# Two attention layers with product-key expert feed-forward layers

A Trainium2 kernel in raw Bass, and a series of changes to it. Each change is traced through the code, then its result is given.

The kernel runs two attention layers over a 16-row meta tile and two 128-row tiles, each followed by a feed-forward layer that picks experts by product keys. SP streams weight blocks through six buffers. Pool gathers expert rows by index into sixteen ring slots, eight for the u table and eight for the v table. For 33 groups of 16 picks, DVE multiplies each u row with the token row and sums it, ACT applies GELU and builds diagonal matrices, and PE sums the weighted v rows, all but the last group's four `TAIL` rows, in PSUM banks 6 and 7, while attention and projection steps fill the gaps of the same loop. Explicit semaphores order the engines, among them `s_ld`, `s_dots` and `s_vused` for the ring and `s_ev` and `s_S` for PSUM evictions.

## The inputs

The reference program's inputs, by name, type and shape:

~~~text
x: float32 [1, 256, 1024]
meta_tokens: float32 [16, 1024]
a_norm: float32 [1, 1024]
a_w_in: float32 [1, 1024, 1860]
a_q_norm: float32 [1, 128]
a_k_norm: float32 [1, 128]
a_w_o: float32 [1, 1024, 1024]
kv_norm: float32 [1024]
kv_w: float32 [1024, 512]
b_norm: float32 [1, 1024]
b_w_q: float32 [1, 1024, 1024]
b_w_o: float32 [1, 1024, 1024]
ffn_norm: float32 [2, 1024]
peer_w_q: float32 [2, 1024, 2048]
peer_subkeys: float32 [2, 2, 128, 128]
peer_u: float32 [2, 16384, 1024]
peer_v: float32 [2, 16384, 1024]
~~~

## The kernel

This version passes the check below. Parts that the changes do not touch are left out, as marked.

~~~python
from contextlib import ExitStack
import concourse.bass as bass
from concourse import mybir
F32 = mybir.dt.float32
U32 = mybir.dt.uint32
ALU = mybir.AluOpType
ACT = mybir.ActivationFunctionType
AX = mybir.AxisListType
P = 128
D = 1024
KC = D // P
META = 16
TILES = 3
NT = [META, P, P]
OFF = [0, META, META + P]
T = META + 2 * P
KEYS = [META, META + P, T]
HEADS = 8
KV = 2
GROUP = HEADS // KV
IDX_HEADS = 4
TOPK = 64
Q_COLS = HEADS * 128
A_COLS = 1860
EXPERTS = 16384
NKEYS = 128
SEL = 16
GT = 16
SCALE = 128.0 ** -0.5
IDX_SCALE = 1.0 / 16.0
EPS = 1e-6
NEG = -1.0e30
MASKED = -3.0e38
TAKEN = -3.4e38
TAKEN_BELOW = -3.2e38
WB = 6
RING = 8
LAG = 13
TAIL = (9, 11, 13, 15)
XC = META + P
class Chain:
    def __init__(self, eng, sem):
        self.eng, self.sem, self.n = eng, sem, 0
    def mark(self, ins):
        self.n += 1
        ins.then_inc(self.sem, 1)
    def need(self):
        self.eng.wait_ge(self.sem, self.n)
    def do(self, ins):
        self.mark(ins)
        self.need()
def build(nc, x, meta, a_norm, a_w_in, a_q_norm, a_k_norm, a_w_o, kv_norm, kv_w, b_norm, b_w_q, b_w_o,
# ... lines 53 to 55 left out
    with ExitStack() as ctx:
        def sb(name, cols, dt=F32, rows=P):
            return ctx.enter_context(nc.sbuf_tensor(name, [rows, cols], dt))
        def sem(name):
            return ctx.enter_context(nc.semaphore(name))
        bank = ctx.enter_context(nc.psum_tensor("banks", [P, 8, 512], F32))
# ... lines 62 to 75 left out
        QT = qt_t[:, :].rearrange("p (s m n) -> p s m n", s=2, n=XC)
        qm_t = sb("meta_queries_T", 2 * P)
        QM = qm_t[:, :].rearrange("p (c m) -> p c m", c=2)
# ... lines 79 to 81 left out
        XR = xr_t[:, :].rearrange("p (i d) -> p i d", d=D)
        dg_t = sb("diagonals", 16 * P)
        DG = dg_t[:, :].rearrange("p (k m) -> p k m", m=P)
        l_t = sb("logits", GROUP * T)
        L = l_t[:, :].rearrange("p (h k) -> p h k", k=T)
# ... lines 87 to 89 left out
        SC, WK = e_t[:, 0:T], e_t[:, T:2 * T]
# ... lines 91 to 95 left out
        PT = pt_t[:, :].rearrange("p (j m) -> p j m", m=512)
        TMP = pt_t[:, 0:1280]
# ... lines 98 to 100 left out
        PJ = {1: s_t[:, 0:1920], 0: xr_t[:, 0:1920], 2: re_t[:, 256:2176]}
        PJ = {(i, part): a for i, a in PJ.items() for part in ("x", "k", "qa", "qb")}
        PJ[0, "q"], PJ[2, "q"], PJ[2, "k"] = xr_t[:, 0:Q_COLS], xr_t[:, 2 * D:2 * D + Q_COLS], s_t[:, D:D + 1280]
        PJ = {k: a.rearrange("p (b d) -> p b d", d=P) for k, a in PJ.items()}
        JUNK, JUNKQ, TMPX = DG[:, 0:8, :], DG[:, 8:16, :], dg_t[:, D:D + 160]
        XH = sb("x_norm", D)
        grow = sb("ffn_gain_row", D)
        V_t = sb("values", TILES * 256)
        V = V_t[:, :].rearrange("p (i d) -> p i d", d=256)
# ... lines 110 to 115 left out
        WI = WI_t[:, :].rearrange("p (i h) -> p i h", i=TILES)
        BIAS = sb("bias", T)
        BIAS0 = sb("bias_T0", META)
        LATER = sb("later", T + 1)
        rope_t = sb("rope", TILES * 48)
        RO = rope_t[:, :].rearrange("p (i c) -> p i c", c=48)
# ... lines 122 to 131 left out
        XS = sb("select_tokens", P)
        XSEL = sb("tokens_of_rows", META)
# ... lines 134 to 143 left out
        OH = sb("one_hot", 2 * 256)
        id_f = sb("id_f", 3 * SEL)
        IDS = [sb(f"ids{p}", SEL, U32) for p in range(4)]
        nb0 = sb("minus_best", 1)
        GE = sb("gate_exp", SEL)
        GS = sb("gate_sum", 2)
        GA = [sb(f"gates{p}", SEL) for p in range(4)]
        DOT = [sb(f"dots{p}", SEL) for p in range(2)]
        GL = sb("gelu", SEL)
        AV = [sb(f"activations{p}", SEL) for p in range(2)]
        SSQ = sb("sum_squares", 11)
        MS = sb("mean_squares", 11)
        RT = sb("roots", 11)
        RS = sb("rstd", 11)
        nt_ = sb("newton", 1)
        hs = sb("head_sums", 40)
        hs0 = sb("head_sums0", 40)
        red = sb("reductions", 24)
        m8 = sb("max8", 8)
        s_x = [sem(f"s_x{i}") for i in range(TILES)]
        s_small = sem("s_small")
        s_rope = sem("s_rope")
        s_win = [sem(f"s_win{c}") for c in range(8)]
        s_wb = [sem(f"s_wb{k}") for k in range(WB)]
        s_wbu = sem("s_wbu")
        s_wqu = sem("s_wqu")
        s_h0 = sem("s_h0")
        s_h0s = sem("s_h0s")
        s_h0S = sem("s_h0S")
# ... lines 173 to 207 left out
        s_probb = sem("s_probb")
        s_PTp = sem("s_PTp")
        s_PT = sem("s_PT")
        s_PTd = sem("s_PTd")
        s_pv = sem("s_pv")
        s_oT = sem("s_oT")
        s_wo = sem("s_wo")
        s_res = sem("s_res")
        s_ld = [sem(f"s_ld{k}") for k in range(16)]
        s_xr = sem("s_xr")
        s_xr0 = sem("s_xr0")
        s_xp = sem("s_xp")
        s_s = sem("s_s")
        s_S = sem("s_S")
        s_best = sem("s_best")
        s_gexp = sem("s_gexp")
        s_ids = sem("s_ids")
        s_dots = sem("s_dots")
        s_gelu = sem("s_gelu")
# ... lines 227 to 233 left out
        NORM = {("a", 1): 0, ("a", 0): 1, ("a", 2): 2, ("f0", 1): 3, ("f0", 0): 4, ("f0", 2): 5,
                ("b", 0): 6, ("b", 1): 7, ("f1", 1): 8, ("b", 2): 9, ("f1", 2): 10}
        XTC = [2, 4, 6, 8, 10, 12, 14, 18, 20, 24, 26]
        GAIN = {"a": 0, "kv": 1, "b": 2, "f0": 3, "f1": 4}
        PARTS = {p: n + 1 for n, p in enumerate(((1, "x"), (0, "x"), (0, "k"), (1, "k"), (1, "qa"), (1, "qb"),
                                                 (2, "x"), (2, "k"), (2, "q"), (0, "q")))}
        EVICTED = {p: n + 1 for n, p in enumerate(((1, "x"), (0, "x"), (1, "qa"), (1, "qb"), (2, "x"), (2, "q"), (0, "q")))}
        COPIED = {0: 1, 1: 2, 2: 3}
        NORMED = {p: n + 1 for n, p in enumerate(((0, "k"), (1, "k"), (1, "qa"), (1, "qb"), (2, "k"), (2, "q"), (0, "q")))}
        INDEXED = {1: 1, 0: 2, 2: 3}
        TURNED = {p: n + 1 for n, p in enumerate(("x", "k", (1, "qa"), (1, "qb"), (2, "x"), (2, "k"), (2, "q"), (0, "q")))}
        WITH_Q = {(1, "qa"): 1, (1, "qb"): 2, (2, "q"): 3, (0, "q"): 4}
        KEPT = {"x": 1, "k": 2, (2, "x"): 3, (2, "k"): 4}
        ATT = {(0, 1): 0, (0, 0): 1, (0, 2): 2, (1, 1): 3, (1, 2): 4}
        STEPS = {(0, 1): 0, (0, 2): 24, (1, 1): 48, (1, 2): 84}
        WO_FIRST = (0, 1, 4, 5, 2, 3, 6, 7)
        STREAM = [("a_wo", m) for m in WO_FIRST] + [("pq0", m) for m in range(16)] + \
# ... lines 251 to 253 left out
        EVENTS = {}
# ... lines 255 to 258 left out
        SCORES = {}
# ... lines 260 to 262 left out
        WO_CHUNK = {(0, 1): 0, (0, 2): 2, (1, 1): 4, (1, 2): 6}
        PBANK = {(1, "x"): 3, (0, "x"): 7, (0, "k"): 6, (1, "k"): 2, (1, "qa"): 0, (1, "qb"): 1, (2, "x"): 7, (2, "k"): 7,
                 (2, "q"): 6, (0, "q"): 6}
        PCOLS = {"x": (1536, A_COLS), "k": (1024, 1536), "qa": (0, 512), "qb": (512, 1024)}
        def turn_bank(l, i, g, j):
            return 2 - 2 * g + j if (l, i) == (0, 1) else (0, 4, 5)[j]
        def pv_bank(l, i, g):
            return 4 if (l, i) == (0, 1) else 3
        def logit_banks(l, i, g):
            n, keys = NT[i], KEYS[i]
            if (l, i) == (0, 1):
                return bank[:n, 2 - 2 * g:4 - 2 * g, :].rearrange("p b (t k) -> p (b t) k", k=256)[:, :, :keys]
            return bank[:n, 0:4, :keys]
        def weights_at(l, i, g):
            return XH[:, :].rearrange("p (j m) -> p j m", m=512) if (l, i, g) == (0, 1, 1) else PT
        def logits_at(l, i, g):
            return R4 if (l, i, g) == (0, 1, 1) else L
        PTD = {(0, 1): 0, (0, 2): 2, (1, 1): 4, (1, 2): 6}
        FIN = {(0, 1): 1, (0, 0): 2, (0, 2): 3, (1, 1): 4, (1, 2): 5}
        HEAD_RANGE = {"q": (0, 8), "qa": (0, 4), "qb": (4, 8), "k": (8, 10)}
        def first_block(l, i, kind):
            at = {"wo": 0, "pq": 8} if l == 0 else {"kv": 0, "bq": 4, "wo": 12, "pq": 20}
            return STEPS[l, i] + at[kind]
        GROUPS = ([(0, 1, j) for j in range(8)] + [(0, 0, 0)] + [(0, 2, j) for j in range(8)] +
                  [(1, 1, j) for j in range(8)] + [(1, 2, j) for j in range(8)])
        NG = len(GROUPS)
        ROUTE_STEPS = 9
        ROUTE_AT = {}
        for _m in range(1, NG):
            for _p in range(ROUTE_STEPS):
                _at = (15 if _m == 2 else max(16 * (_m - 1) - 3, 0)) + _p
                ROUTE_AT.setdefault(divmod(_at, 16), []).append((_m, _p))
        ENDS = {7: (0, 1), 8: (0, 0), 16: (0, 2), 24: (1, 1), 32: (1, 2)}
        X_BANKS = ((110, 127, (0, 1), (0, 0, 0)), (131, 143, (0, 0), None), (147, 189, (0, 2), None),
                   (263, 271, (0, 2), (1, 1, 3)), (275, 317, (1, 1), None),
                   (391, 399, (1, 1), (1, 2, 3)), (403, 527, (1, 2), None))
        XP = bank[:, 0:2, :].rearrange("p b n -> p (b n)")
        X_ROWS = {(0, 1): 1, (0, 0): 2, (0, 2): 3, (1, 1): 4, (1, 2): 5}
        def half_work(l, i, g, slots):
            return [(k, name, l, i, g) for k, name in zip(slots, ("logits", "soft_a", "soft_b", "turn", "turned", "pv"))] + \
                ([(slots[2] + 1, "soft_c", l, i, g), (slots[2] + 2, "soft_d", l, i, g)] if l else [])
        def norm_work(k, kind, i):
            return [(k, "norm", kind, i), (k + 1, "xhT", kind, i), (k + 2, "xT", kind, i)]
        def blocks_work(name, what, blocks, slots):
            return [(k, name, *what, m) for m, k in zip(blocks, slots, strict=True)]
        def attention_a():
            wo, pq = ("wo", (0, 2)), ("pq", (0, 2))
            return ([(2, "pj", 2, "q"), (9, "pj", 0, "q")] +
# ... lines 311 to 337 left out
        for first, steps in ((0, attention_a()), (9, attention_b(1)), (17, attention_b(2))):
            for slot, *what in steps:
                work.setdefault(GROUPS[first + slot // 16], []).append((slot % 16, *what))
        def gaps(steps, n, slot):
            for k, name, *what in work.get(GROUPS[n], ()):
                if k == slot and name in steps:
                    steps[name](*what)
        block = ctx.enter_context(nc.Block())
        @block.sync
        def _(sp):
            sp.dma_start(hx[:, 1, :], x[0, 0:P, :]).then_inc(s_x[1], 16)
            w_rows = a_w_in[0].rearrange("(c p) n -> p c n", p=P)
            def w_in(k, part):
                a, z = PCOLS[part]
                for hf in range(2):
                    c = slice(4 * hf, 4 * hf + 4)
                    w = w_q[:, c, a:z] if a < Q_COLS else w_r[:, c, a - Q_COLS:z - Q_COLS]
                    sp.dma_start(w, w_rows[:, c, a:z]).then_inc(s_win[2 * k + hf], 16)
            for n, g in enumerate((a_norm[0], kv_norm, b_norm[0], ffn_norm[0], ffn_norm[1])):
                sp.dma_start(g_rows[8 * n:8 * n + 8, :], g.rearrange("(c p) -> c p", p=P)).then_inc(s_small, 16)
            w_in(0, "x")
            sp.dma_start(sk_rows, peer_subkeys.rearrange("l c k d -> k (l c) d")).then_inc(s_sk, 16)
            sp.dma_start(hx[:META, 0, :], meta).then_inc(s_x[0], 16)
            for k, part in enumerate(("x", "k", "qa", "qb")):
                if k:
                    w_in(k, part)
                if part == "x":
                    sp.dma_start(RO[:META, 0, :], rope[0:META, :]).then_inc(s_rope, 16)
                    sp.dma_start(RO[:, 1:3, :], rope[META:T, :].rearrange("(i p) c -> p i c", p=P)).then_inc(s_rope, 16)
                    sp.dma_start(qg[:, :], a_q_norm.broadcast_to([P, P])).then_inc(s_rope, 16)
                    sp.dma_start(kg[:, :], a_k_norm.broadcast_to([P, P])).then_inc(s_rope, 16)
                if part == "k":
                    sp.dma_start(hx[:, 2, :], x[0, P:2 * P, :]).then_inc(s_x[2], 16)
            sp.dma_start(grow[:, :], ffn_norm[0:1].broadcast_to([P, D])).then_inc(s_grow, 16)
            rows = {"a_wo": a_w_o[0], "b_wo": b_w_o[0], "pq0": peer_w_q[0], "pq1": peer_w_q[1], "kv": kv_w,
                    "b_wq": b_w_q[0]}
            rows = {k: w.rearrange("(c p) n -> p c n", p=P) for k, w in rows.items()}
            for b, (kind, m) in enumerate(STREAM):
                if b >= WB:
                    sp.wait_ge(s_wbu, b - WB + 1)
                if b == STEPS[1, 1]:
                    sp.wait_ge(s_xr, 3)
                    sp.dma_start(grow[:, :], ffn_norm[1:2].broadcast_to([P, D])).then_inc(s_grow, 16)
                at, cols = 2 * (m % 4), 512 * (m // 4)
                if STEPS[0, 1] + 8 <= b < STEPS[0, 1] + 12:
                    at, cols = 4 * (m % 2), 256 * (m // 2)
                    sp.dma_start(wb1[:, b % WB, :, :], rows[kind][:, at:at + 4, cols:cols + 256]).then_inc(s_wb[b % WB], 16)
                else:
                    sp.dma_start(wb[:, b % WB, :, :], rows[kind][:, at:at + 2, cols:cols + 512]).then_inc(s_wb[b % WB], 16)
            for i in (1, 2):
                sp.wait_ge(s_fin, FIN[1, i])
                sp.dma_start(out[0, (i - 1) * P:i * P, :], hx[:, i, :]).then_inc(s_out, 16)
            sp.wait_ge(s_out, 32)
        @block.gpsimd
        def _(pool):
            c = Chain(pool, s_constp)
            pool.memset(ones[:, :], 1.0).then_inc(s_ones, 1)
            c.do(pool.memset(ident[:, :], 0.0))
            pool.affine_select(out=ident[:, :], in_=ident[:, :], compare_op=ALU.not_equal, fill=1.0, base=0,
                               pattern=[[-1, P]], channel_multiplier=1).then_inc(s_ident, 1)
            pool.memset(XSEL[:, :], 0.0)
            pool.memset(l_t[:, :], 0.0)
            pool.memset(BIAS0[:, :], 0.0)
            pool.memset(LATER[:, :], -MASKED)
            c.do(pool.iota(iota16[:, :], pattern=[[1, SEL]], base=0, channel_multiplier=0,
                           allow_small_or_imprecise_dtypes=True))
            pool.wait_ge(s_ident, 1)
            pool.tensor_copy(XS[:GT, :].rearrange("p (h t) -> p h t", t=GT),
                             ident[:GT, :GT].unsqueeze(1).broadcast_to([GT, HEADS, GT]))
            pool.affine_select(out=LATER[:, :], in_=LATER[:, :], compare_op=ALU.is_ge, fill=MASKED,
                               base=P + META, pattern=[[-1, T + 1]], channel_multiplier=1)
            pool.affine_select(out=BIAS0[:META, :], in_=BIAS0[:META, :], compare_op=ALU.is_ge,
                               fill=NEG, base=0, pattern=[[-1, META]], channel_multiplier=1).then_inc(s_const, 1)
            for h in range(HEADS):
                c.do(pool.affine_select(out=XSEL[:, :], in_=XSEL[:, :], compare_op=ALU.not_equal, fill=1.0,
                                        base=-META * h, pattern=[[-1, META]], channel_multiplier=1))
            pool.sem_inc(s_const, 1)
            def gather(table, ids, k, slot):
                pool.indirect_dma_start(
                    out=ring[:, slot, :], out_offset=None, in_=table,
                    in_offset=bass.IndirectOffsetOnAxis(ap=ids[:, k:k + 1], axis=0)).then_inc(s_ld[slot], 16)
            def u_rows_of(n, k):
                if k == 0:
                    pool.wait_ge(s_ids, n + 1)
                    if n == 0:
                        pool.wait_ge(s_proj, PARTS[2, "k"])
                if 16 * n + k >= RING:
                    pool.wait_ge(s_dots, 16 * n + k + 1 - RING)
                gather(u_rows, IDS[n % 4], k, k % RING)
            def v_rows_of(n, k):
                if n == 0 and k < RING:
                    if k < RING - 1:
                        pool.wait_ge(s_wqu, k + 1)
                    else:
                        pool.wait_ge(s_proj, PARTS[0, "q"])
                if 16 * n + k >= RING:
                    pool.wait_ge(s_vused, 16 * n + k + 1 - RING)
                gather(v_rows, IDS[n % 4], k, RING + k % RING)
            for s in range(16 * NG + LAG):
                if s >= LAG:
                    v_rows_of((s - LAG) // 16, (s - LAG) % 16)
                if s < 16 * NG:
                    u_rows_of(s // 16, s % 16)
        @block.scalar
        def _(act):
            c = Chain(act, s_actc)
            A = act.activation
            def norm(kind, i):
                k, n = NORM[kind, i], NT[i]
                if k:
                    act.wait_ge(s_xhT, 2 * k)
                if k > 3:
                    act.wait_ge(s_xr, (1, 2, 3, 3, 3, 4, 4)[k - 4])
                if kind == "a":
                    act.wait_ge(s_x[i], 16)
                elif kind == "b":
                    act.wait_ge(s_fin, FIN[0, i])
                else:
                    act.wait_ge(s_res, WO_CHUNK[0 if kind == "f0" else 1, i or 2] + 2)
                A(XH[:n, :], hx[:n, i, :], ACT.Square, accum_out=SSQ[:n, k:k + 1]).then_inc(s_ssq, 1)
                act.wait_ge(s_ms, k + 1)
                A(RT[:n, k:k + 1], MS[:n, k:k + 1], ACT.Sqrt).then_inc(s_root, 1)
                act.wait_ge(s_rstd, k + 1)
                A(XH[:n, :], hx[:n, i, :], ACT.Copy, scale=RS[:n, k:k + 1]).then_inc(s_xh, 1)
            def project(i, part):
                n, b, pj = NT[i], PBANK[i, part], PJ[i, part]
# ... lines 464 to 484 left out
            def qk(i, part):
                n, h0, h1 = NT[i], *HEAD_RANGE[part]
                act.wait_ge(s_hms, NORMED[i, part])
                own = hs0 if (i, part) == (0, "q") else hs
                A(own[:n, 20 + h0:20 + h1], own[:n, h0:h1], ACT.Sqrt).then_inc(s_hroot, 1)
            def qk_out(i, part):
                n, (h0, h1) = NT[i], HEAD_RANGE[part]
                act.wait_ge(s_qkT, TURNED[i, part])
                if part in ("qa", "qb"):
                    src = bank[:, 4 if part == "qa" else 5, :].rearrange("p (h n) -> p h n", n=n)
                else:
                    src = bank[:, 0:2, :].rearrange("p b (h n) -> p (b h) n", n=n) if n == P else \
                        bank[:, 0, :8 * n].rearrange("p (h n) -> p h n", n=n)
                A(qT[i][:, h0:h1, :], src, ACT.Copy).then_inc(s_qk, 1)
# ... lines 499 to 507 left out
            def soft(l, i, g):
# ... lines 509 to 511 left out
                if l == 0:
                    z = logits_at(l, i, g)[:n, :, :keys]
                    A(z, z, ACT.Exp).then_inc(s_e2, 1)
                else:
                    c.do(A(E4[:n, :, :keys], E4[:n, :, :keys], ACT.Exp, scale=-1.0))
                    A(E4[:n, :, :keys], E4[:n, :, :keys], ACT.Ln, bias=1.0).then_inc(s_e2, 1)
            def soft_d(l, i, g):
                n, keys, u = NT[i], KEYS[i], 2 * ATT[l, i] + g
                act.wait_ge(s_e3, u - 6 + 1)
                A(L[:n, :, :keys], L[:n, :, :keys], ACT.Exp).then_inc(s_probb, 1)
            def turned(l, i, g):
                n, u = NT[i], 2 * ATT[l, i] + g
                act.wait_ge(s_PTp, u + 1)
                A(weights_at(l, i, g)[:n, i, :GROUP * n], bank[:n, turn_bank(l, i, g, i), :GROUP * n], ACT.Copy).then_inc(s_PT, 1)
                if (l, i, g) == (0, 1, 0):
                    A(weights_at(l, i, g)[:META, 0, :GROUP * n], bank[:META, turn_bank(l, i, g, 0), :GROUP * n], ACT.Copy).then_inc(s_PTd, 1)
            def pv(l, i, g):
                n, u = NT[i], 2 * ATT[l, i] + g
                act.wait_ge(s_pv, u + 1)
                A(oT[i][:, GROUP * g:GROUP * (g + 1), :],
                  bank[:, pv_bank(l, i, g), :GROUP * n].rearrange("p (h n) -> p h n", n=n), ACT.Copy).then_inc(s_oT, 1)
            def pq(l, i, m):
# ... lines 534 to 537 left out
                b = 2 + 2 * (e % 2)
                act.wait_ge(s_wbu, first_block(l, i, "pq") + m + 1)
                if se:
                    act.wait_ge(s_s, se - 1)
                if (l, i, q) == (0, 1, 0):
                    A(QT[:, 0, 2:4, 0:P], bank[:, b + 1, 0:2 * P].rearrange("p (m n) -> p m n", n=P), ACT.Copy).then_inc(s_ev, 1)
                    return
                src = bank[:, b:b + 2, 0:2 * w].rearrange("p b (m n) -> p b m n", n=w)
                if w == XC:
                    A(QM[:, :, :].rearrange("p c (h t) -> p h c t", t=META)[:, 2 * q:2 * q + 2], src[:, :, :, 0:META], ACT.Copy)
                A(QT[:, q % 2, :, 0:w].rearrange("p (b m) n -> p b m n", b=2), src, ACT.Copy).then_inc(s_ev, 1)
            def scores(l, i, q):
                se = SCORES[l, i, q]
# ... lines 551 to 557 left out
                if (l, i) == (0, 1):
                    act.wait_ge(s_rstd, NORM["f0", 1] + 1)
                    h, root = 1 if q == 0 else 0, RS[:, NORM["f0", 1]:NORM["f0", 1] + 1]
                    A(S0[:, 2 * q + h:2 * q + 2, :], bank[:, q % 2, 2 * P * h:].rearrange("p (h k) -> p h k", k=2 * P), ACT.Copy,
# ... lines 562 to 564 left out
            def first_head():
                act.wait_ge(s_wbu, first_block(0, 1, "pq") + 2)
                A(QT[:, 0, 0:2, 0:P], bank[:, 2, 0:2 * P].rearrange("p (m n) -> p m n", n=P), ACT.Copy).then_inc(s_h0, 1)
                act.wait_ge(s_h0s, 1)
                act.wait_ge(s_rstd, NORM["f0", 1] + 1)
                A(S0[:, 0, :], bank[:, 1, 0:2 * P], ACT.Copy, scale=RS[:, NORM["f0", 1]:NORM["f0", 1] + 1]).then_inc(s_h0S, 1)
            def kv(i, m):
                if m < 3:
                    return
                e = EVENTS[1, i, "kv", 0]
                act.wait_ge(s_wbu, first_block(1, i, "kv") + 4)
                a, w = (0, META + P) if i == 1 else (META + P, P)
                A(kT[:, :, a:a + w], bank[:, 2:4, :w], ACT.Copy).then_inc(s_ev, 1)
                if i == 1:
                    A(V[:META, 0, :], bank[:META, 5, 0:256], ACT.Copy)
                A(V[:, i, :], bank[:, 4, 0:256], ACT.Copy).then_inc(s_ev, 1)
            def bq(i, m):
                if m % 4 < 3:
                    return
                e = EVENTS[1, i, "bq", m // 4]
                act.wait_ge(s_wbu, first_block(1, i, "bq") + m + 1)
                A(qT[i][:, m - 3:m + 1, :], bank[:, 2 + 2 * (e % 2), :].rearrange("p (h n) -> p h n", n=P), ACT.Copy).then_inc(s_ev, 1)
            gap = {"norm": norm, "qk": qk, "qk_out": qk_out, "soft_a": soft, "soft_d": soft_d, "turned": turned,
                   "pv": pv, "pq": pq, "scores": scores, "kv": kv, "bq": bq, "pj": project}
# ... lines 589 to 607 left out
            turned(0, 1, 0)
            soft(0, 1, 1)
            pv(0, 1, 0)
            turned(0, 1, 1)
            pv(0, 1, 1)
            select(2)
            norm("f0", 1)
            def gate_exp(m):
                act.wait_ge(s_best, m + 1)
                A(GE[:, :], best[:, :], ACT.Exp, bias=nb0[:, :], accum_out=GS[:, 0:1]).then_inc(s_gexp, 1)
            def gelu(n, half):
                a = slice(8 * half, 8 * half + 8)
                act.wait_ge(s_dots, 16 * n + 8 * half + 8)
                if n:
                    act.wait_ge(s_act, 2 * n + half - 1)
                A(GL[:, a], DOT[n % 2][:, a], ACT.Gelu).then_inc(s_gelu, 1)
            def x_to_banks(w):
                first, _, (l, i), scores_before = X_BANKS[w]
                act.wait_ge(s_xr, X_ROWS[l, i])
                if scores_before:
                    act.wait_ge(s_S, SCORES[scores_before] + 1)
                else:
                    act.wait_ge(s_dots, X_BANKS[w - 1][1] + 1)
                A(XP, XR[:, i, :], ACT.Copy).then_inc(s_xp, 1)
            def diagonals(n, half):
                act.wait_ge(s_act, 2 * n + half + 1)
                w, own = (P, ident) if GROUPS[n][1] else (META, XSEL)
                for k in range(8 * half, 8 * half + 8):
                    if n and k % 4 == 0:
                        act.wait_ge(s_vused, 16 * (n - 1) + k + 4)
                    A(DG[:, k, :w], own[:, :], ACT.Copy, scale=AV[n % 2][:, k:k + 1]).then_inc(s_DG, 1)
            first_head()
            pq(0, 1, 3)
# ... lines 641 to 666 left out
        def _(dve):
# ... lines 668 to 672 left out
            def inverse_root(dst, ms, root, tmp):
                c.do(dve.reciprocal(dst, root))
                c.do(tt(tmp, ms, dst, ALU.mult))
                c.do(tt(tmp, tmp, dst, ALU.mult))
                c.do(ts(tmp, tmp, -0.5, 1.5, ALU.mult, ALU.add))
                return tt(dst, dst, tmp, ALU.mult)
            def norm(kind, i):
                k, n = NORM[kind, i], NT[i]
                dve.wait_ge(s_ssq, k + 1)
                ts(MS[:n, k:k + 1], SSQ[:n, k:k + 1], 1.0 / D, EPS, ALU.mult, ALU.add).then_inc(s_ms, 1)
                dve.wait_ge(s_root, k + 1)
                inverse_root(RS[:n, k:k + 1], MS[:n, k:k + 1], RT[:n, k:k + 1], nt_[:n, 0:1]).then_inc(s_rstd, 1)
            def xt(kind, i):
# ... lines 686 to 693 left out
                for hf in range(2):
                    dve.wait_ge(s_xhT, 2 * k + hf + 1)
                    src = bank[:, 4 + hf, :4 * n].rearrange("p (c n) -> p c n", n=n)
                    for gain, dst in outs:
# ... lines 698 to 722 left out
            def project(i):
                n, b = NT[i], PBANK[i, "k"]
                dve.wait_ge(s_proj, PARTS[i, "k"])
                dve.tensor_copy(PJ[i, "k"][:n, 8:10, :], bank[:n, b, 0:256].rearrange("p (b d) -> p b d", d=P))
                dve.tensor_copy(V[:n, i, :], bank[:n, b, 256:512]).then_inc(s_pjd, 1)
            def index(i):
                n, pj, a = NT[i], PJ[i, "x"], 0 if i else 4
                dve.wait_ge(s_pj, EVICTED[i, "x"])
                heads = pj[:n, 12:15, :].rearrange("p b (t d) -> p (b t) d", d=64)
                c.do(rotate(heads[:, a:5, :], i, 8, 32, 5 - a, TMPX))
                dve.tensor_copy(pj[:n, 14, 64:128], pj[:n, 14, 0:64]).then_inc(s_ix, 1)
# ... lines 734 to 763 left out
            def qk_a(i, part):
                qk(i, part, 1)
            def qk_b(i, part):
                qk(i, part, 2)
            def index_out(i):
                dve.wait_ge(s_qkT, TURNED["x" if i == 1 else (2, "x")])
                b = 2 if i == 1 else 6
                dve.tensor_copy(qiT[i][:, :, :], bank[:, b, 0:256].rearrange("p (h n) -> p h n", n=P))
                if i == 1:
                    dve.tensor_copy(kiT[:, 0:META], bank[:, b, 384:400])
                dve.tensor_copy(kiT[:, OFF[i]:OFF[i] + P], bank[:, b, 256:384]).then_inc(s_qkd, 1)
            def k_out(i):
                dve.wait_ge(s_qkT, TURNED["k" if i == 1 else (2, "k")])
                b = 3 if i == 1 else 0
                if i == 1:
                    dve.tensor_copy(kT[:, :, 0:META], bank[:, b, 256:288].rearrange("p (h n) -> p h n", n=META))
                dve.tensor_copy(kT[:, :, OFF[i]:OFF[i] + P], bank[:, b, 0:256].rearrange("p (h n) -> p h n", n=P)).then_inc(s_qkd, 1)
            def later(i, strict):
                a = P + META - OFF[i] + strict
                return LATER[:NT[i], a:a + KEYS[i]]
# ... lines 784 to 798 left out
            def turned(l, i, g):
                n, u = NT[i], 2 * ATT[l, i] + g
                if i:
                    dve.wait_ge(s_PTp, u + 1)
                    for j in range(i):
                        kn = NT[j]
                        ins = dve.tensor_copy(weights_at(l, i, g)[:kn, j, :GROUP * n], bank[:kn, turn_bank(l, i, g, j), :GROUP * n])
                    ins.then_inc(s_PTd, 1)
            def soft_a(l, i, g):
# ... lines 808 to 811 left out
                if l == 0:
# ... lines 813 to 816 left out
                    c.do(dve.reduce_max(red[:n, r:r + 4], z, AX.X))
                    tt(z, z, red[:n, r:r + 4].unsqueeze(2).broadcast_to([n, GROUP, keys]), ALU.subtract).then_inc(s_e1, 1)
                else:
                    ts(z, logit_banks(l, i, g), SCALE, None, ALU.mult).then_inc(s_zread, 1)
                    dve.wait_ge(s_zread, u + 1)
                    stt(E4[:n, :, :keys], z, -1.0, z, ALU.mult, ALU.max).then_inc(s_e1, 1)
            def soft_b(l, i, g):
                n, keys = NT[i], KEYS[i]
# ... lines 825 to 827 left out
                if l == 0:
                    c.do(dve.reduce_sum(red[:n, r + 4:r + 8], z, AX.X))
                    c.do(dve.reciprocal(red[:n, r + 8:r + 12], red[:n, r + 4:r + 8]))
                    tt(z, z, red[:n, r + 8:r + 12].unsqueeze(2).broadcast_to([n, GROUP, keys]), ALU.mult).then_inc(s_prob, 1)
                    return
                e = E4[:n, :, :keys]
# ... lines 834 to 836 left out
            def soft_c(l, i, g):
                n, keys = NT[i], KEYS[i]
                c.need()
                for h in range(GROUP):
                    ins = dve.tensor_tensor_scan(C4[:n, h, 0:keys][:, ::-1], ones[:n, :].broadcast_to([n, keys]),
                                                 E4[:n, h, 0:keys][:, ::-1], 0.0, ALU.mult, ALU.add)
                c.mark(ins)
            def soft_d(l, i, g):
                n, keys = NT[i], KEYS[i]
                z, cs = logits_at(l, i, g)[:n, :, :keys], C4[:n, :, :keys]
                mask = later(i, 1).unsqueeze(1).broadcast_to([n, GROUP, keys])
                c.need()
                c.do(tt(z, z, cs, ALU.subtract))
                tt(z, z, mask, ALU.min).then_inc(s_e3, 1)
            def res(l, i, m):
                q = WO_CHUNK[l, i] + m
                dve.wait_ge(s_wo, q + 1)
                d = slice(512 * m, 512 * m + 512)
                if (l, i) == (0, 2):
                    tt(hx[:META, 0, d], hx[:META, 0, d], bank[:META, 4, :], ALU.add)
                tt(hx[:, i, d], hx[:, i, d], bank[:, 3 + 2 * m, :], ALU.add).then_inc(s_res, 1)
            gap = {"norm": norm, "xT": xt, "qk_a": qk_a, "qk_b": qk_b, "pick": select, "soft_a": soft_a, "soft_b": soft_b, "soft_c": soft_c, "soft_d": soft_d,
                   "turned": turned, "res": res,
# ... lines 860 to 886 left out
            select(2, range(0, 4))
            res(0, 1, 0)
            res(0, 1, 1)
            xt("f0", 1)
            norm("f0", 1)
            xrow(0, 1)
            def route(m, p):
                l, i, j = GROUPS[m]
                s0 = S0[:, j if i else 8, :]
                if p:
                    c.need()
                if p == 0:
                    if m:
                        dve.wait_ge(s_S, SCORES[l, i, j // 2] + 1)
                    else:
                        dve.wait_ge(s_h0S, 1)
                    for h in range(2):
                        ins = dve.max(top[:, 16 * h:16 * h + 8], s0[:, P * h:P * h + P])
                    c.mark(ins)
                elif p == 1:
                    for h in range(2):
# ... lines 908 to 926 left out
                elif p == 5:
                    c.do(dve.max(best[:, 8:16], cand2[:, :]))
                    dve.max_index(pick[:, 8:16], best[:, 8:16], cand2[:, :])
                    ts(nb0[:, :], best[:, 0:1], -1.0, None, ALU.mult).then_inc(s_best, 1)
                elif p == 6:
                    dve.wait_ge(s_best, m + 1)
# ... lines 933 to 943 left out
                    c.mark(ins)
                else:
                    c.do(dve.reduce_sum(id_f[:, 0:32], OH[:, :].rearrange("p (k a) -> p k a", a=16), AX.X))
                    c.do(stt(id_f[:, 32:48], id_f[:, 0:16], float(NKEYS), id_f[:, 16:32], ALU.mult, ALU.add))
                    if m >= 4:
                        dve.wait_ge(s_vused, 16 * (m - 3))
                    ts(IDS[m % 4][:, :], id_f[:, 32:48], float(EXPERTS * l), None, ALU.add).then_inc(s_ids, 1)
                    dve.wait_ge(s_gexp, m + 1)
                    c.do(dve.reciprocal(GS[:, 1:2], GS[:, 0:1]))
                    c.do(ts(GA[m % 4][:, :], GE[:, :], GS[:, 1:2], None, ALU.mult))
            def weigh(n, half):
                a = slice(8 * half, 8 * half + 8)
                dve.wait_ge(s_gelu, 2 * n + half + 1)
                if n >= 2:
                    dve.wait_ge(s_DG, 16 * (n - 2) + 8 * half + 8)
                tt(AV[n % 2][:, a], GL[:, a], GA[n % 4][:, a], ALU.mult).then_inc(s_act, 1)
            def fin(n):
                l, i = ENDS[n]
                dve.wait_ge(s_vused, 16 * n + 16 - (len(TAIL) if n == NG - 1 else 0))
                tt(hx[:NT[i], i, :], hx[:NT[i], i, :], bank[:NT[i], 6:8, :].rearrange("p b n -> p (b n)"), ALU.add).then_inc(s_fin, 1)
            for p in range(ROUTE_STEPS):
                route(0, p)
            qk(2, "k")
            k_out(2)
            for n in range(NG):
                for k in range(16):
                    slot, x_row = k % RING, XR[:, GROUPS[n][1], :]
                    for w, (first, last, _, _) in enumerate(X_BANKS):
                        if first == 16 * n + k:
                            dve.wait_ge(s_xp, w + 1)
                        if first <= 16 * n + k <= last:
                            x_row = XP
                    dve.wait_ge(s_ld[slot], 16 * (2 * n + k // RING + 1))
                    if 16 * n + k:
                        dve.wait_ge(s_dots, 16 * n + k)
                    stt(ring[:, slot, :], ring[:, slot, :], 1.0, x_row, ALU.mult, ALU.mult,
                        accum_out=DOT[n % 2][:, k:k + 1]).then_inc(s_dots, 1)
                    if n and k == 2:
                        weigh(n - 1, 1)
                    if k == 10:
                        weigh(n, 0)
                    if k == 14 and n - 1 in ENDS:
                        fin(n - 1)
                    gaps(gap, n, k)
                    for m, p in ROUTE_AT.get((n, k), ()):
                        route(m, p)
            weigh(NG - 1, 1)
            dve.wait_ge(s_act, 2 * NG)
            for k in TAIL:
                slot = RING + k % RING
                dve.wait_ge(s_ld[slot], 16 * (2 * NG - 2 + k // RING + 1))
                c.do(stt(hx[:, 2, :], ring[:, slot, :], AV[(NG - 1) % 2][:, k:k + 1], hx[:, 2, :], ALU.mult, ALU.add))
            fin(NG - 1)
        @block.tensor
        def _(pe):
            mm = pe.matmul
            def put(dst, src):
                return pe.transpose(dst, src, ident[:src.shape[0], :src.shape[0]])
            pe.wait_ge(s_ident, 1)
            pe.wait_ge(s_small, 80)
            put(bank[:, 0, 0:40], g_rows[:40, :]).then_inc(s_tr, 1)
            def xht(kind, i):
# ... lines 1006 to 1011 left out
                for hf in range(2):
# ... lines 1013 to 1016 left out
                    for m in range(4):
                        cc = 4 * hf + m
                        ins = put(bank[:, 4 + hf, m * n:m * n + n], src[:, P * cc:P * cc + P])
                    ins.then_inc(s_xhT, 1)
            def project(i, part, chunks=range(KC)):
                n, b = NT[i], PBANK[i, part]
                src, o = (xT, META) if i == 1 else (xT2, META if i else 0)
                if chunks[0] == 0:
                    pe.wait_ge(s_xT, XTC[NORM["a", i]])
                    if (i, part) == (1, "k"):
                        pe.wait_ge(s_qkd, KEPT["x"])
# ... lines 1028 to 1137 left out
            def weights(b):
                pe.wait_ge(s_wb[b % WB], 16 * (b // WB + 1))
                return wb[:, b % WB, :, :]
            def two_banks(e):
                if e >= 2:
                    pe.wait_ge(s_ev, e - 1)
                return 2 + 2 * (e % 2)
# ... lines 1145 to 1197 left out
            def first_scores():
                pe.wait_ge(s_h0, 1)
                for k in range(2):
                    ins = mm(bank[:, 1, P * k:P * k + P], QT[:, 0, k, 0:P], skT[:, k, :], start=True, stop=True)
                ins.then_inc(s_h0s, 1)
            def xrow0():
                pe.wait_ge(s_xh, NORM["f0", 0] + 1)
                for m in range(2):
                    ins = mm(bank[:, m, :], XS[:META, :], XH[:META, 512 * m:512 * m + 512], start=True, stop=True)
                ins.then_inc(s_xr0, 1)
            def kv(i, m):
# ... lines 1209 to 1215 left out
                for k in range(2):
# ... lines 1217 to 1221 left out
                    if i == 1:
                        ins = mm(bank[:META, 5, 0:256], xT2[:, cc, 0:META], ws[:, k, 256:512], start=first, stop=last)
                ins.then_inc(s_wbu, 1)
            def bq(i, m):
                b, e = first_block(1, i, "bq") + m, EVENTS[1, i, "bq", m // 4]
                to = two_banks(e) if m % 4 == 0 else 2 + 2 * (e % 2)
                ws = weights(b)
                for k in range(2):
                    cc = 2 * (m % 4) + k
                    for h in range(4):
                        ins = mm(bank[:, to, P * h:P * h + P], ws[:, k, P * h:P * h + P], xT[:, cc, META:META + P],
                                 start=cc == 0 and h == 0, stop=cc == KC - 1, skip_group_check=True)
                ins.then_inc(s_wbu, 1)
            gap = {"xhT": xht, "qkT": qk_t, "logits": logits, "turn": turn, "pv": pv, "wo": wo,
                   "pq": pq, "scores": scores, "xrow0": xrow0, "kv": kv, "bq": bq}
# ... lines 1237 to 1280 left out
            first_scores()
            pq(0, 1, 3)
            project(2, "k", range(6, 8))
            scores(0, 1, 0)
            project(2, "q")
            k_t(2)
            project(0, "q")
            def v_sum(n, k):
                l, i, j = GROUPS[n]
                w, slot = (P if i else META), RING + k % RING
                if n == NG - 1 and k in TAIL:
                    return
                if k == 0 and n == 0:
                    pe.wait_ge(s_pj, EVICTED[0, "q"])
                elif k == 0 and n - 1 in ENDS:
                    pe.wait_ge(s_fin, FIN[l, i] - 1)
                pe.wait_ge(s_DG, 16 * n + k + 1)
                pe.wait_ge(s_ld[slot], 16 * (2 * n + k // RING + 1))
                first = k == 0 and (n == 0 or n - 1 in ENDS)
                for m in range(2):
                    ins = mm(bank[:w, 6 + m, :], DG[:, k, :w], ring[:, slot, 512 * m:512 * m + 512],
                             start=first, stop=k == (14 if n == NG - 1 else 15) and n in ENDS)
                ins.then_inc(s_vused, 1)
            pe.wait_ge(s_const, 2)
            for s in range(16 * NG + LAG):
                if s >= LAG:
                    v_sum((s - LAG) // 16, (s - LAG) % 16)
                if s < 16 * NG:
                    gaps(gap, s // 16, s % 16)
_INS = ["x", "meta_tokens", "a_norm", "a_w_in", "a_q_norm", "a_k_norm", "a_w_o", "kv_norm", "kv_w", "b_norm",
        "b_w_q", "b_w_o", "ffn_norm", "peer_w_q", "peer_subkeys", "peer_u", "peer_v"]
def _rope_table():
    import numpy as np
    pos = np.arange(T, dtype=np.float32)
    cols = []
    for r in (32, 16):
        inv = np.float32(500000.0) ** (-np.arange(r // 2, dtype=np.float32) * np.float32(2.0) / np.float32(r))
        ang = pos[:, None] * inv[None, :].astype(np.float32)
        cols += [np.cos(ang), np.sin(ang)]
    return np.ascontiguousarray(np.concatenate(cols, axis=1).astype(np.float32))
def kernel(**inputs):
# ... lines 1322 to 1327 left out
    for name in _INS + ["rope"]:
        a = _rope_table() if name == "rope" else _np.ascontiguousarray(inputs[name])
        arrays[f"in_{name}_dram"] = a
        args.append(nc.dram_tensor(f"in_{name}_dram", a.shape, _mybir.dt.from_np(a.dtype), kind="ExternalInput").ap())
    args.append(nc.dram_tensor("out_0_dram", (1, 2 * P, D), F32, kind="ExternalOutput").ap())
# ... lines 1333 to 1336 left out
~~~

## The check

Each version is built for the chip and then run in the instruction-level simulator with its race detector on. The run must end, and the outputs must be finite and agree with the reference within bounds. A version can fail by a data race (a PSUM bank conflict among them), a semaphore race, a deadlock, NaN or inf, wrong values, a read of memory that it has not written, or a refusal by the build. The simulator fills memory that was never written with NaN and refuses most reads of bytes that still belong to an earlier tile.

## Change 1, to the kernel above

~~~diff
--- before.py
+++ after.py
@@ -37,6 +37,7 @@
 RING = 8
 LAG = 13
 TAIL = (9, 11, 13, 15)
+U_FROM, V_FROM = 400, 384
 XC = META + P
 class Chain:
     def __init__(self, eng, sem):
@@ -160,6 +161,8 @@
         hs0 = sb("head_sums0", 40)
         red = sb("reductions", 24)
         m8 = sb("max8", 8)
+        U_LATE = [wb_t[:, D * k:D * k + D] for k in range(WB)]
+        V_LATE = [hx[:, 0, :], XR[:, 0, :], q_t[1][:, :], q_t[2][:, :], x2_t[:, 0:D], grow[:, :], XH[:, :], o_t[1][:, :]]
         s_x = [sem(f"s_x{i}") for i in range(TILES)]
         s_small = sem("s_small")
         s_rope = sem("s_rope")
@@ -214,6 +217,8 @@
         s_wo = sem("s_wo")
         s_res = sem("s_res")
         s_ld = [sem(f"s_ld{k}") for k in range(16)]
+        s_lu = [sem(f"s_lu{k}") for k in range(len(U_LATE))]
+        s_lv = [sem(f"s_lv{k}") for k in range(len(V_LATE))]
         s_xr = sem("s_xr")
         s_xr0 = sem("s_xr0")
         s_xp = sem("s_xp")
@@ -292,6 +297,21 @@
             for _p in range(ROUTE_STEPS):
                 _at = (15 if _m == 2 else max(16 * (_m - 1) - 3, 0)) + _p
                 ROUTE_AT.setdefault(divmod(_at, 16), []).append((_m, _p))
+        def place_of(r, slot0, first, late, landed):
+            if r < first:
+                slot = slot0 + r % RING
+                return ring[:, slot, :], s_ld[slot], 16 * (r // RING + 1)
+            turn, j = divmod(r - first, RING + len(late))
+            if j < len(late):
+                return late[j], landed[j], 16 * (turn + 1)
+            slot = slot0 + j - len(late)
+            return ring[:, slot, :], s_ld[slot], 16 * (first // RING + turn + 1)
+        def row_before(r, first, late):
+            return r - RING if r < first else r - RING - len(late) if r >= first + len(late) else -1
+        def u_place(r):
+            return place_of(r, 0, U_FROM, U_LATE, s_lu)
+        def v_place(r):
+            return place_of(r, RING, V_FROM, V_LATE, s_lv)
         ENDS = {7: (0, 1), 8: (0, 0), 16: (0, 2), 24: (1, 1), 32: (1, 2)}
         X_BANKS = ((110, 127, (0, 1), (0, 0, 0)), (131, 143, (0, 0), None), (147, 189, (0, 2), None),
                    (263, 271, (0, 2), (1, 1, 3)), (275, 317, (1, 1), None),
@@ -412,27 +432,34 @@
                 c.do(pool.affine_select(out=XSEL[:, :], in_=XSEL[:, :], compare_op=ALU.not_equal, fill=1.0,
                                         base=-META * h, pattern=[[-1, META]], channel_multiplier=1))
             pool.sem_inc(s_const, 1)
-            def gather(table, ids, k, slot):
+            def gather(table, ids, k, place, landed):
                 pool.indirect_dma_start(
-                    out=ring[:, slot, :], out_offset=None, in_=table,
-                    in_offset=bass.IndirectOffsetOnAxis(ap=ids[:, k:k + 1], axis=0)).then_inc(s_ld[slot], 16)
+                    out=place, out_offset=None, in_=table,
+                    in_offset=bass.IndirectOffsetOnAxis(ap=ids[:, k:k + 1], axis=0)).then_inc(landed, 16)
             def u_rows_of(n, k):
                 if k == 0:
                     pool.wait_ge(s_ids, n + 1)
                     if n == 0:
                         pool.wait_ge(s_proj, PARTS[2, "k"])
-                if 16 * n + k >= RING:
-                    pool.wait_ge(s_dots, 16 * n + k + 1 - RING)
-                gather(u_rows, IDS[n % 4], k, k % RING)
+                r = 16 * n + k
+                if r == U_FROM:
+                    pool.wait_ge(s_wbu, len(STREAM))
+                if row_before(r, U_FROM, U_LATE) >= 0:
+                    pool.wait_ge(s_dots, row_before(r, U_FROM, U_LATE) + 1)
+                gather(u_rows, IDS[n % 4], k, *u_place(r)[:2])
             def v_rows_of(n, k):
                 if n == 0 and k < RING:
                     if k < RING - 1:
                         pool.wait_ge(s_wqu, k + 1)
                     else:
                         pool.wait_ge(s_proj, PARTS[0, "q"])
-                if 16 * n + k >= RING:
-                    pool.wait_ge(s_vused, 16 * n + k + 1 - RING)
-                gather(v_rows, IDS[n % 4], k, RING + k % RING)
+                r = 16 * n + k
+                if r == V_FROM:
+                    pool.wait_ge(s_xr, X_ROWS[1, 2])
+                    pool.wait_ge(s_xhT, 2 * len(NORM))
+                if row_before(r, V_FROM, V_LATE) >= 0:
+                    pool.wait_ge(s_vused, row_before(r, V_FROM, V_LATE) + 1)
+                gather(v_rows, IDS[n % 4], k, *v_place(r)[:2])
             for s in range(16 * NG + LAG):
                 if s >= LAG:
                     v_rows_of((s - LAG) // 16, (s - LAG) % 16)
@@ -967,16 +994,16 @@
             k_out(2)
             for n in range(NG):
                 for k in range(16):
-                    slot, x_row = k % RING, XR[:, GROUPS[n][1], :]
+                    (place, landed, value), x_row = u_place(16 * n + k), XR[:, GROUPS[n][1], :]
                     for w, (first, last, _, _) in enumerate(X_BANKS):
                         if first == 16 * n + k:
                             dve.wait_ge(s_xp, w + 1)
                         if first <= 16 * n + k <= last:
                             x_row = XP
-                    dve.wait_ge(s_ld[slot], 16 * (2 * n + k // RING + 1))
+                    dve.wait_ge(landed, value)
                     if 16 * n + k:
                         dve.wait_ge(s_dots, 16 * n + k)
-                    stt(ring[:, slot, :], ring[:, slot, :], 1.0, x_row, ALU.mult, ALU.mult,
+                    stt(place, place, 1.0, x_row, ALU.mult, ALU.mult,
                         accum_out=DOT[n % 2][:, k:k + 1]).then_inc(s_dots, 1)
                     if n and k == 2:
                         weigh(n - 1, 1)
@@ -990,9 +1017,9 @@
             weigh(NG - 1, 1)
             dve.wait_ge(s_act, 2 * NG)
             for k in TAIL:
-                slot = RING + k % RING
-                dve.wait_ge(s_ld[slot], 16 * (2 * NG - 2 + k // RING + 1))
-                c.do(stt(hx[:, 2, :], ring[:, slot, :], AV[(NG - 1) % 2][:, k:k + 1], hx[:, 2, :], ALU.mult, ALU.add))
+                place, landed, value = v_place(16 * (NG - 1) + k)
+                dve.wait_ge(landed, value)
+                c.do(stt(hx[:, 2, :], place, AV[(NG - 1) % 2][:, k:k + 1], hx[:, 2, :], ALU.mult, ALU.add))
             fin(NG - 1)
         @block.tensor
         def _(pe):
~~~

Peer rows from U_FROM and V_FROM on are gathered into additional reused buffers, U_LATE and V_LATE, alongside the ring slots. Two things are to be checked: whether the waits on s_wbu, s_xr and s_xhT order every earlier access to those buffers, x2_t included, before their first gather, and whether place_of and row_before give each row the matching s_ld, s_lu or s_lv count and previous occupant.

`u_rows_of` holds row 400 until `s_wbu` reaches `len(STREAM)`, and a block's increment rides on its last matmul. `v_rows_of` holds row 384 until `s_xr` is 5 and `s_xhT` is 22, two per entry of `NORM`. The last of these rides on a PE transpose, and the Trainium skill's TensorE page has matmuls complete in program order, so PE's earlier reads, `x2_t` included, are over.

On Pool, rows 384 to 391 go to `V_LATE` and raise `s_lv`. Row 392 takes slot 8 after row 376 and lifts `s_ld[8]` from 48 × 16 = 768 to 784. Row 408 takes it next, for 800, once `s_vused` is 393.

PE's `v_sum` still computes `slot = RING + k % RING` and waits for `16 * (2 * n + k // RING + 1)`. Row 384 asks for 784, which row 392's gather supplies, so rows 384 to 391 are summed from the wrong rows, a fault only a finished run could show. Row 392 asks for 16 × 50 = 800. Only row 408's gather gives that; Pool holds it at `s_vused` 392, and PE's row 392 would add the next. Neither moves.

Verdict: it deadlocks.

Result: the version deadlocked.

~~~text
DeadlockException: Deadlock detected!
simulate(): machine quiescent with 18 timeline(s) still parked — deadlock:
  Core 0: PL waits for PE, PE waits for PL.
  Core 0: PL is stuck at I-3697 (RegisterMove, just before kernel.py:436): s_vused (Sem209) is 392 and must be >= 393. PE I-13246 (Matmult, kernel.py:1328) would add 1, but comes 1 instruction after I-13245, where PE is stuck; 131 more instructions would add to it.
  Core 0: PE is stuck at I-13245 (Matmult, kernel.py:1328): s_ld8 (Sem175) is 784 and must be >= 800. PL I-3698 (DMACopy, kernel.py:436) would add 16, but comes 1 instruction after I-3697, where PL is stuck; 7 more instructions would add to it.
  Core 0: SP is stuck at I-311 (DMACopy, kernel.py:409): s_fin (Sem210) is 3 
~~~

## Change 2, to the kernel above

~~~diff
--- before.py
+++ after.py
@@ -1,3 +1,4 @@
+from collections import namedtuple
 from contextlib import ExitStack
 import concourse.bass as bass
 from concourse import mybir
@@ -298,6 +299,14 @@
                    (391, 399, (1, 1), (1, 2, 3)), (403, 527, (1, 2), None))
         XP = bank[:, 0:2, :].rearrange("p b n -> p (b n)")
         X_ROWS = {(0, 1): 1, (0, 0): 2, (0, 2): 3, (1, 1): 4, (1, 2): 5}
+        Picks = namedtuple("Picks", "S1 cand cand2 top_f pick_a pick_f gate_exp")
+        IN_SBUF = Picks(S1, cand, cand2, top_f, pick_a, pick_f, GE)
+        IN_BANK = Picks(bank[:, 3, 0:256], bank[:, 3, 256:512], bank[:, 3, 0:256], bank[:, 2, 0:32],
+                        bank[:, 2, 32:64].bitcast(U32), bank[:, 2, 64:96], bank[:, 2, 96:112])
+        GL_BANK = bank[:, 2, 112:128]
+        BANK_ROUTE, BANK_GELU = 26, 25
+        def picks(m):
+            return IN_BANK if m >= BANK_ROUTE else IN_SBUF
         def half_work(l, i, g, slots):
             return [(k, name, l, i, g) for k, name in zip(slots, ("logits", "soft_a", "soft_b", "turn", "turned", "pv"))] + \
                 ([(slots[2] + 1, "soft_c", l, i, g), (slots[2] + 2, "soft_d", l, i, g)] if l else [])
@@ -614,13 +623,14 @@
             norm("f0", 1)
             def gate_exp(m):
                 act.wait_ge(s_best, m + 1)
-                A(GE[:, :], best[:, :], ACT.Exp, bias=nb0[:, :], accum_out=GS[:, 0:1]).then_inc(s_gexp, 1)
+                A(picks(m).gate_exp[:, :], best[:, :], ACT.Exp, bias=nb0[:, :], accum_out=GS[:, 0:1]).then_inc(s_gexp, 1)
             def gelu(n, half):
                 a = slice(8 * half, 8 * half + 8)
                 act.wait_ge(s_dots, 16 * n + 8 * half + 8)
                 if n:
                     act.wait_ge(s_act, 2 * n + half - 1)
-                A(GL[:, a], DOT[n % 2][:, a], ACT.Gelu).then_inc(s_gelu, 1)
+                to = GL_BANK if n >= BANK_GELU else GL
+                A(to[:, a], DOT[n % 2][:, a], ACT.Gelu).then_inc(s_gelu, 1)
             def x_to_banks(w):
                 first, _, (l, i), scores_before = X_BANKS[w]
                 act.wait_ge(s_xr, X_ROWS[l, i])
@@ -893,8 +903,11 @@
             def route(m, p):
                 l, i, j = GROUPS[m]
                 s0 = S0[:, j if i else 8, :]
+                S1, cand, cand2, top_f, pick_a, pick_f, gate = picks(m)
                 if p:
                     c.need()
+                elif m == BANK_ROUTE:
+                    dve.wait_ge(s_ev, EVENTS[1, 2, "pq", 2] + 1)
                 if p == 0:
                     if m:
                         dve.wait_ge(s_S, SCORES[l, i, j // 2] + 1)
@@ -950,13 +963,14 @@
                     ts(IDS[m % 4][:, :], id_f[:, 32:48], float(EXPERTS * l), None, ALU.add).then_inc(s_ids, 1)
                     dve.wait_ge(s_gexp, m + 1)
                     c.do(dve.reciprocal(GS[:, 1:2], GS[:, 0:1]))
-                    c.do(ts(GA[m % 4][:, :], GE[:, :], GS[:, 1:2], None, ALU.mult))
+                    c.do(ts(GA[m % 4][:, :], gate[:, :], GS[:, 1:2], None, ALU.mult))
             def weigh(n, half):
                 a = slice(8 * half, 8 * half + 8)
                 dve.wait_ge(s_gelu, 2 * n + half + 1)
                 if n >= 2:
                     dve.wait_ge(s_DG, 16 * (n - 2) + 8 * half + 8)
-                tt(AV[n % 2][:, a], GL[:, a], GA[n % 4][:, a], ALU.mult).then_inc(s_act, 1)
+                gelu = GL_BANK if n >= BANK_GELU else GL
+                tt(AV[n % 2][:, a], gelu[:, a], GA[n % 4][:, a], ALU.mult).then_inc(s_act, 1)
             def fin(n):
                 l, i = ENDS[n]
                 dve.wait_ge(s_vused, 16 * n + 16 - (len(TAIL) if n == NG - 1 else 0))
~~~

From BANK_ROUTE and BANK_GELU on, the routing scratch moves to PSUM banks 2 and 3, with gate_exp and GL_BANK in bank 2. Two things are to be checked: whether the s_ev wait places the first routing write after the last pq use of banks 2 and 3, and whether ACT's gate_exp and gelu writes never overlap DVE's route or weigh accesses to bank 2.

At position 391 of the dot loop DVE waits for `s_xp` 6. ACT raises it in `x_to_banks(5)`, after `act.wait_ge(s_S, SCORES[scores_before] + 1)` for (1, 2, 3), and those scores are products of the last `pq` eviction. `route(26, 0)` sits at 16 × 25 − 3 = 397, so its `s_ev` wait is met and `pq` has left banks 2 and 3.

Step 5, at 402, ends by writing `nb0` with `then_inc(s_best, 1)`. ACT's `gate_exp(26)` waits for `s_best` 27 and writes `bank[:, 2, 96:112]`. DVE's step 6, at 403, opens on the same 27, its own increment. Step 5's `max_index` completed `pick`, and the steps before the last turn it into `pick_a` and `pick_f`, columns 32 to 96 of bank 2. The `s_gexp` wait stands in the last step, at 405. DVE's `s_xp` wait at 403 is for a copy that asks DVE for no more than `s_dots` 400, and from `route(27, 6)`, at 419, on there is no such wait.

One increment thus releases both engines into bank 2, all partitions. The Trainium skill's PSUM page makes any two engines on one bank and quadrant collide, disjoint columns included. `gelu(25, 0)`, the first GELU in that bank, waits for `s_dots` 408 and comes later.

Verdict: it fails with a data race.

Result: the version failed with a data race.

~~~text
PsumBankConflict: PSUM bank conflict (core 0): DVE WRITE(banks) and the earlier Activation WRITE(banks) both use PSUM bank 2, partitions 0-31, and nothing orders them: the earlier instruction is Activation instruction #655 and engine DVE is only synchronized with Activation instructions through #646. Two engines may not access one 2048-byte PSUM bank within the same 32-partition quadrant at the same time, reads included and whether or not their bytes overlap (here partitions 0-127 on Activation and 0-127 on DVE): the bank is one single-ported RAM per partition and the hardware does not arbitrate. On trn2 the NEFF runs to completion and NRT reports TRAINIUM_NC_ERROR_TYPE_PSUM_COLLISION (NRT_EXEC_COMPLETED_WITH_ERR, code 1004), a colliding read can return corrupted data and a colliding Activation or DVE write is mostly dropped; measured for every pairing of a PE write, an Activation read or write and a DVE read or write in one block, clean across quadrants and across banks. Order the two with a semaphore wait, or put them on different banks. (neuron-cc's scheduler fences such pairs, in a pass concourse does not run; Tile serializes the accesses to each PSUM bank.)
[cut]
~~~

## Change 3, to the kernel above

This one passes the check and is taken as given; later changes start from it.

~~~diff
--- before.py
+++ after.py
@@ -1,3 +1,4 @@
+from collections import namedtuple
 from contextlib import ExitStack
 import concourse.bass as bass
 from concourse import mybir
@@ -298,6 +299,14 @@
                    (391, 399, (1, 1), (1, 2, 3)), (403, 527, (1, 2), None))
         XP = bank[:, 0:2, :].rearrange("p b n -> p (b n)")
         X_ROWS = {(0, 1): 1, (0, 0): 2, (0, 2): 3, (1, 1): 4, (1, 2): 5}
+        Picks = namedtuple("Picks", "S1 cand cand2 top_f pick_a pick_f gate_exp")
+        IN_SBUF = Picks(S1, cand, cand2, top_f, pick_a, pick_f, GE)
+        IN_BANK = Picks(bank[:, 3, 0:256], bank[:, 3, 256:512], bank[:, 3, 0:256], bank[:, 2, 0:32],
+                        bank[:, 2, 32:64].bitcast(U32), bank[:, 2, 64:96], bank[:, 5, 0:16])
+        GL_BANK = bank[:, 4, 0:16]
+        BANK_ROUTE, BANK_GELU = 26, 25
+        def picks(m):
+            return IN_BANK if m >= BANK_ROUTE else IN_SBUF
         def half_work(l, i, g, slots):
             return [(k, name, l, i, g) for k, name in zip(slots, ("logits", "soft_a", "soft_b", "turn", "turned", "pv"))] + \
                 ([(slots[2] + 1, "soft_c", l, i, g), (slots[2] + 2, "soft_d", l, i, g)] if l else [])
@@ -614,13 +623,14 @@
             norm("f0", 1)
             def gate_exp(m):
                 act.wait_ge(s_best, m + 1)
-                A(GE[:, :], best[:, :], ACT.Exp, bias=nb0[:, :], accum_out=GS[:, 0:1]).then_inc(s_gexp, 1)
+                A(picks(m).gate_exp[:, :], best[:, :], ACT.Exp, bias=nb0[:, :], accum_out=GS[:, 0:1]).then_inc(s_gexp, 1)
             def gelu(n, half):
                 a = slice(8 * half, 8 * half + 8)
                 act.wait_ge(s_dots, 16 * n + 8 * half + 8)
                 if n:
                     act.wait_ge(s_act, 2 * n + half - 1)
-                A(GL[:, a], DOT[n % 2][:, a], ACT.Gelu).then_inc(s_gelu, 1)
+                to = GL_BANK if n >= BANK_GELU else GL
+                A(to[:, a], DOT[n % 2][:, a], ACT.Gelu).then_inc(s_gelu, 1)
             def x_to_banks(w):
                 first, _, (l, i), scores_before = X_BANKS[w]
                 act.wait_ge(s_xr, X_ROWS[l, i])
@@ -893,8 +903,11 @@
             def route(m, p):
                 l, i, j = GROUPS[m]
                 s0 = S0[:, j if i else 8, :]
+                S1, cand, cand2, top_f, pick_a, pick_f, gate = picks(m)
                 if p:
                     c.need()
+                elif m == BANK_ROUTE:
+                    dve.wait_ge(s_ev, EVENTS[1, 2, "pq", 2] + 1)
                 if p == 0:
                     if m:
                         dve.wait_ge(s_S, SCORES[l, i, j // 2] + 1)
@@ -950,13 +963,14 @@
                     ts(IDS[m % 4][:, :], id_f[:, 32:48], float(EXPERTS * l), None, ALU.add).then_inc(s_ids, 1)
                     dve.wait_ge(s_gexp, m + 1)
                     c.do(dve.reciprocal(GS[:, 1:2], GS[:, 0:1]))
-                    c.do(ts(GA[m % 4][:, :], GE[:, :], GS[:, 1:2], None, ALU.mult))
+                    c.do(ts(GA[m % 4][:, :], gate[:, :], GS[:, 1:2], None, ALU.mult))
             def weigh(n, half):
                 a = slice(8 * half, 8 * half + 8)
                 dve.wait_ge(s_gelu, 2 * n + half + 1)
                 if n >= 2:
                     dve.wait_ge(s_DG, 16 * (n - 2) + 8 * half + 8)
-                tt(AV[n % 2][:, a], GL[:, a], GA[n % 4][:, a], ALU.mult).then_inc(s_act, 1)
+                gelu = GL_BANK if n >= BANK_GELU else GL
+                tt(AV[n % 2][:, a], gelu[:, a], GA[n % 4][:, a], ALU.mult).then_inc(s_act, 1)
             def fin(n):
                 l, i = ENDS[n]
                 dve.wait_ge(s_vused, 16 * n + 16 - (len(TAIL) if n == NG - 1 else 0))
~~~

## Change 4, on top of change 3

~~~diff
--- before.py
+++ after.py
@@ -907,7 +907,7 @@
                 if p:
                     c.need()
                 elif m == BANK_ROUTE:
-                    dve.wait_ge(s_ev, EVENTS[1, 2, "pq", 2] + 1)
+                    dve.wait_ge(s_ev, EVENTS[1, 2, "pq", 3] + 1)
                 if p == 0:
                     if m:
                         dve.wait_ge(s_S, SCORES[l, i, j // 2] + 1)
~~~

The wait on s_ev that opens route at BANK_ROUTE now names EVENTS[1, 2, "pq", 3] instead of event 2. Two things are to be checked: whether ACT performs that pq eviction without depending on DVE work placed after the wait, and whether the new count still implies that the earlier evictions from banks 2 and 3 have finished before IN_BANK is written.

The wait stands in `route(26, 0)`, at position 16 × 25 − 3 = 397 of DVE's dot loop. At position 391 DVE has already waited for `s_xp` 6. ACT raises that in `x_to_banks(5)`, behind `act.wait_ge(s_S, SCORES[scores_before] + 1)` with `scores_before` (1, 2, 3). These scores multiply the `QT` slice filled by the eviction that is event 3. ACT has therefore evicted it before DVE issues row 391's dot, six positions ahead of the wait, and no later DVE work is asked for.

Each printed increment of `s_ev` rides on an ACT copy out of a bank, in `pq`, `kv` or `bq`, and the Trainium skill's PSUM page calls ScalarE's queue strict FIFO. A count that includes event 3 includes event 2 and all before it, whichever of banks 2 to 5 each used. Each `pq` copy first waits on `s_wbu` for its block, so PE's writes to those banks are over too. Event 3 is the last of tile (1, 2), the last tile, so banks 2 and 3, where `route` writes its `IN_BANK` views, have no other user left.

Verdict: it passes the check.

Result: the version passed the check.
